# A change to a kernel

A Trainium2 kernel in Tile for eight cores. Each change is traced through the code before it is run; then its result is given, and at the end why.

## The inputs

From the reference program:

~~~python
D_MODEL = 1024
BATCH = 1
SEQ = 1024
DEPTH = 1
N_MIXERS = 3
N_POOL_LAYERS = len(range(0, DEPTH, N_MIXERS))
N_SC_LAYERS = len(range(1, DEPTH, N_MIXERS))
N_CF_LAYERS = len(range(2, DEPTH, N_MIXERS))
POOL_WINDOWS = (2, 4, 8, 16)
N_POOL_GROUPS = len(POOL_WINDOWS)
POOL_GROUP_DIM = D_MODEL // N_POOL_GROUPS
MAX_POOL = max(POOL_WINDOWS)
SHORT_CONV_WIDTH = 3
CONFORMER_KERNEL = 31
N_EXPERTS = 32
TOP_K = 4
EXPERT_DIM = D_MODEL
SWIGLU_LIMIT = 7.0
SWIGLU_ALPHA = 1.702
EXPERT_BLOCK = 128
DEEPNORM_ALPHA = (2.0 * DEPTH) ** 0.25
DEEPNORM_BETA = (8.0 * DEPTH) ** -0.25
LN_EPS = 1e-5
kernel_name = "hybrid_pool_shortconv_conformer_moe_deepnorm"
_drawn_inputs = setup_float32
def setup_float32(seed: int = 0) -> dict:
    key = jax.random.key(0)
    keys = iter(jax.random.split(key, 32))
    def nrm(shape, scale):
        return scale * jax.random.normal(next(keys), shape, jnp.float32)
    d, f = D_MODEL, EXPERT_DIM
    return {
        "x": nrm((BATCH, SEQ, d), 1.0),
        "pool_w": nrm((N_POOL_LAYERS, N_POOL_GROUPS, POOL_GROUP_DIM, POOL_GROUP_DIM),
                      DEEPNORM_BETA * POOL_GROUP_DIM ** -0.5),
        "pool_scale": 1.0 + nrm((N_POOL_LAYERS, d), 0.1),
        "sc_w_in": nrm((N_SC_LAYERS, d, 3 * d), d ** -0.5),
        "sc_conv_w": nrm((N_SC_LAYERS, SHORT_CONV_WIDTH, d), SHORT_CONV_WIDTH ** -0.5),
        "sc_w_out": nrm((N_SC_LAYERS, d, d), DEEPNORM_BETA * d ** -0.5),
        "cf_w_in": nrm((N_CF_LAYERS, d, 2 * d), d ** -0.5),
        "cf_b_in": nrm((N_CF_LAYERS, 2 * d), 0.02),
        "cf_dw_w": nrm((N_CF_LAYERS, CONFORMER_KERNEL, d), CONFORMER_KERNEL ** -0.5),
        "cf_dw_b": nrm((N_CF_LAYERS, d), 0.02),
        "cf_ln_g": 1.0 + nrm((N_CF_LAYERS, d), 0.02),
        "cf_ln_b": nrm((N_CF_LAYERS, d), 0.02),
        "cf_w_out": nrm((N_CF_LAYERS, d, d), DEEPNORM_BETA * d ** -0.5),
        "cf_b_out": nrm((N_CF_LAYERS, d), 0.02),
        "mix_ln_g": 1.0 + nrm((DEPTH, d), 0.02),
        "mix_ln_b": nrm((DEPTH, d), 0.02),
        "router_w": nrm((DEPTH, d, N_EXPERTS), d ** -0.5),
        "router_b": nrm((DEPTH, N_EXPERTS), 0.01),
        "moe_w_gu": nrm((DEPTH, N_EXPERTS, d, 2 * f), d ** -0.5),
        "moe_b_gu": nrm((DEPTH, N_EXPERTS, 2 * f), 0.02),
        "moe_w_dn": nrm((DEPTH, N_EXPERTS, f, d), DEEPNORM_BETA * f ** -0.5),
        "moe_b_dn": nrm((DEPTH, N_EXPERTS, d), 0.02),
        "ffn_ln_g": 1.0 + nrm((DEPTH, d), 0.02),
        "ffn_ln_b": nrm((DEPTH, d), 0.02),
    }
def setup_float32(seed=0):
    import zlib
    import numpy as np
    out = dict(_drawn_inputs(seed))
    spreads = {}
    factors = {'router_b': 3.529,
     'moe_b_gu': 8.0,
     'moe_b_dn': 6.427,
     'ffn_ln_g': 2.813,
     'ffn_ln_b': 2.909}
    for name, (base, spread) in spreads.items():
        noise = np.random.default_rng([zlib.crc32(name.encode()), seed]).standard_normal(out[name].shape)
        drawn = base * np.exp(spread * noise) if base else spread * noise
        out[name] = jnp.asarray(drawn.astype(out[name].dtype))
    for name, factor in factors.items():
        out[name] = (out[name] * factor).astype(out[name].dtype)
    return out
def setup_inputs():
    return {k: jnp.asarray(v).astype(jnp.bfloat16) for k, v in setup_float32(0).items()}
~~~

## The kernel

This version passes the check below.

~~~python
import numpy as np
import ml_dtypes
import concourse.bass as bass
from concourse import mybir
from concourse.libnrt import PhysicalAddress
from concourse.replica_groups import get_dma_mask_from_physical, logical_to_physical_core_id
BF = mybir.dt.bfloat16
F32 = mybir.dt.float32
I32 = mybir.dt.int32
U32 = mybir.dt.uint32
A = mybir.AluOpType
ACT = mybir.ActivationFunctionType
AX = mybir.AxisListType
ALPHA = 2.0 ** 0.25
EPS = 1e-5 / (ALPHA * ALPHA)
W = 256
EARLY_PIECES = 6
HELD_PIECES = 5
WARM0 = 5
WARM = 5
CELL = 32
GROUPS = [list(range(8))]
CUTS = (0, 4, 6, 8)
PIECES = ((1, 256, 512, ((1, 2), (3, 4, 5, 6, 7))), (1, 0, 256, ((1, 2, 3), (4, 5, 6, 7))),
          (0, 0, 512, ((1,), (2, 3), (4, 5, 6, 7))))
def input_shard_spec():
    ax = ("core_a", "core_b", "hbm")
    return {
        "moe_w_gu": (None, ax, None, None),
        "moe_b_gu": (None, ax, None),
        "moe_w_dn": (None, ax, None, None),
    }
def _band_tables():
    own = np.zeros((8, 128, 4, 128), np.float32)
    halo = np.zeros((8, 16, 4, 128), np.float32)
    s = np.arange(128)[:, None]
    q = np.arange(128)[None, :]
    for r in range(8):
        for g, w in enumerate((2, 4, 8, 16)):
            cnt = np.minimum(r * 128 + q + 1, w).astype(np.float32)
            own[r, :, g] = ((q - s >= 0) & (q - s < w)) / cnt - (q == s)
            if r:
                d = q + 16 - np.arange(16)[:, None]
                halo[r, :, g] = ((d >= 0) & (d < w)) / cnt
    return (own.reshape(8, 128, 512).astype(ml_dtypes.bfloat16),
            halo.reshape(8, 16, 512).astype(ml_dtypes.bfloat16))
def _consts():
    i = np.arange(128)
    c = np.zeros((128, 320), np.float32)
    c[:, :128] = np.eye(128)
    c[:, 128:256] = i[:, None] < i[None, :]
    c[:, 256:288] = np.arange(32)[None]
    c[:, 288:320] = np.arange(1, 33)[None]
    return c.astype(ml_dtypes.bfloat16)
def kernel(tc, ins, outs):
    nc = tc.nc
    out = outs[0]
    V, S, P, T, Y = nc.vector, nc.scalar, nc.gpsimd, nc.tensor, nc.sync
    x = ins["x"][0]
    band_own, band_halo = _band_tables()
    band = nc.inline_tensor(band_own, name="band")
    bandh = nc.inline_tensor(band_halo, name="bandh")
    cst = nc.inline_tensor(_consts(), name="cst")
    selt = nc.inline_tensor(np.repeat(np.eye(3), 128, axis=1).astype(ml_dtypes.bfloat16), name="selt")
    pid = Y.partition_id()
    with tc.sbuf_pool(name="per", bufs=1) as per:
        pools = [tc.sbuf_pool(name="wts", bufs=17), tc.sbuf_pool(name="act", bufs=2), tc.psum_pool(name="ps", bufs=2)]
        wts, act, ps = [c.__enter__() for c in pools]
        early_cm = tc.sbuf_pool(name="early", bufs=1)
        early = early_cm.__enter__()
        gub = [ps.tile([128, 2, W], F32, name=f"gub{i}", bufs=1) for i in range(2)]
        turn = [0]
        def bank(tag, shape, dt=F32):
            if tag == "gu":
                turn[0] ^= 1
                v = gub[turn[0]][:].rearrange("p a b -> p (a b)")[:, 0:int(np.prod(shape[1:]))]
                if len(shape) == 3:
                    v = v.rearrange("p (a b) -> p a b", a=shape[1])
                elif len(shape) == 4:
                    v = v.rearrange("p (a b c) -> p a b c", a=shape[1], b=shape[2])
                return v
            return ps.tile(shape, dt, name=tag + "_t", tag=tag)
        xall = [per.tile([128, 8, 512], BF, name=f"xall{h}") for h in range(2)]
        posl = per.tile([128, 8, 4], BF, name="posl")
        full = per.tile([128, 4], BF, name="full")
        most = per.tile([128, 8, 4], BF, name="most")
        over = per.tile([128, 8, 4], BF, name="over")
        overi = per.tile([1, 1], I32, name="overi")
        recv = [per.tile([128, 8, 32, 8], BF, name=f"recv{e}") for e in range(2)]
        recv2 = [per.tile([128, 8, 32, 4], BF, name=f"recv2_{i}") for i in range(2)]
        parts = list(zip(CUTS, CUTS[1:]))
        recv3 = [per.tile([128, 8, 32, b - a], BF, name=f"recv3_{a}") for a, b in parts]
        xo = early.tile([128, 1024], BF, name="xo")
        halo = early.tile([16, 1024], BF, name="halo")
        bt = early.tile([128, 4, 128], BF, name="bt")
        bth = early.tile([16, 4, 128], BF, name="bth")
        con = per.tile([128, 320], BF, name="con")
        wp = early.tile([128, 4, 2, 256], BF, name="wp")
        wr = early.tile([128, 8, 32], BF, name="wr")
        scb = early.tile([128, 4, 256], BF, name="scb")
        rsc = early.tile([128, 1024], BF, name="rsc")
        rmg = early.tile([1, 1024], BF, name="rmg")
        rmb = early.tile([1, 1024], BF, name="rmb")
        rb1 = early.tile([1, 32], BF, name="rb1")
        rows2 = per.tile([33, 1024], BF, name="rows2")
        bdn = per.tile([32, 1024], BF, name="bdn")
        bgu = per.tile([32, 256], BF, name="bgu")
        wz = per.tile([128, 512], BF, name="wz")
        ones1 = per.tile([128, 128], BF, name="ones1")
        V.memset(rsc[:], 0)
        V.memset(wz[:], 0)
        V.memset(ones1[:], 1.0)
        def load_wp(q, h):
            q.dma_start(out=wp[:, 2 * h:2 * h + 2], in_=ins["pool_w"][0, 2 * h:2 * h + 2].rearrange("g (k p) e -> p g k e", p=128))
        load_wp(S, 0)
        S.dma_start(out=rsc[0:1, :], in_=ins["pool_scale"][0:1, :])
        S.dma_start(out=con[:], in_=cst[:, :])
        Y.dma_start(out=xo[:], in_=x[bass.ds(pid * 128, 128), :])
        Y.dma_start(out=bt[:], in_=band[bass.ds(pid, 1)].rearrange("o p (g t) -> (o p) g t", g=4))
        hoff = ((pid + 7) % 8) * 128 + 112
        Y.dma_start(out=halo[:], in_=x[bass.ds(hoff, 16), :])
        Y.dma_start(out=bth[:], in_=bandh[bass.ds(pid, 1)].rearrange("o p (g t) -> (o p) g t", g=4))
        load_wp(Y, 1)
        P.dma_start(out=rmg[:], in_=ins["mix_ln_g"][0:1, :])
        P.dma_start(out=rmb[:], in_=ins["mix_ln_b"][0:1, :])
        P.dma_start(out=wr[:], in_=ins["router_w"][0].rearrange("(k p) e -> p k e", p=128))
        P.dma_start(out=rb1[:], in_=ins["router_b"][0:1, :])
        wgu = [[None] * 8 for _ in range(4)]
        wdn = [[None] * 4 for _ in range(4)]
        todo = [(e, n, q) for e in range(4) for n in (0, 1) for q in range(8 if n == 0 else 4)]
        def stream(k, after=None):
            for _ in range(min(k, len(todo))):
                e, n, q = todo.pop(0)
                src = ins[("moe_w_gu", "moe_w_dn")[n]][0, e].rearrange("(k p) f -> p k f", p=128)
                if (e, n) == (3, 1) and q > 1:
                    w = wts.tile([128, 8, 256], BF, name="wch", tag="w")
                    for lo, hi in ((0, 4), (4, 8)) if q == 2 else ((0, 2), (2, 4), (4, 6), (6, 8)):
                        i = Y.dma_start(out=w[:, lo:hi, :], in_=src[:, lo:hi, q * 256:(q + 1) * 256])
                elif (e, n, q) == (3, 1, 1):
                    w = wts.tile([128, 4, 512], BF, name="wch", tag="w")
                    for k in range(2):
                        i = Y.dma_start(out=w[:, 2 * k:2 * k + 2], in_=src[:, 4 + 2 * k:6 + 2 * k, 0:512])
                else:
                    w = wts.tile([128, 4, 512], BF, name="wch", tag="w")
                    i = Y.dma_start(out=w[:], in_=src[:, q % 2 * 4:q % 2 * 4 + 4, q // 2 * 512:(q // 2 + 1) * 512])
                if after is not None:
                    tc.add_manual_dep(i.ins, after.ins.name,
                                      mybir.DependencyInfo(mybir.DependencyClass.Sync, mybir.DependencyReason.DATA),
                                      reason="the exchange takes the DMA engines first")
                    after = None
                (wgu, wdn)[n][e][q] = w
        stream(EARLY_PIECES)
        Y.dma_start(out=bgu[:], in_=ins["moe_b_gu"][0].rearrange("e (f c) -> (e f) c", c=256))
        Y.dma_start(out=bdn[:], in_=ins["moe_b_dn"][0])
        Y.dma_start(out=rows2[0:1, :], in_=ins["ffn_ln_g"][0:1, :])
        Y.dma_start(out=rows2[32:33, :], in_=ins["ffn_ln_b"][0:1, :])
        ident = con[:, 0:128]
        tri = con[:, 128:256]
        iota0 = con[:, 256:288]
        iota1 = con[:, 288:320]
        mg = early.tile([128, 1024], BF, name="mg")
        mb = early.tile([128, 1024], BF, name="mb")
        fg = per.tile([128, 1024], BF, name="fg")
        fb = per.tile([128, 1024], BF, name="fb")
        hid = [[per.tile([128, 8, W], BF, name=f"hid{i}{j}") for j in range(3)] for i in range(2)]
        yb = [ps.tile([128, 2, W], F32, name=f"yb{i}", bufs=1) for i in range(2)]
        epst = per.tile([128, 1], F32, name="epst")
        dum = per.tile([128, 1], F32, name="dum")
        zer = per.tile([128, 36], BF, name="zer")
        def behind(instr, first):
            tc.add_manual_dep(instr.ins, first.ins.name,
                              mybir.DependencyInfo(mybir.DependencyClass.Sync, mybir.DependencyReason.DATA),
                              reason="later work must not hold up the exchange")
        def preload(f, after):
            S.activation(dum[:], after, f, bias=epst[:, 0:1], scale=0.0)
        order = tc.manual_schedule(engines={mybir.EngineType.PE, mybir.EngineType.Activation, mybir.EngineType.DVE})
        order.__enter__()
        def busy(n, src=None):
            wb = bank("gu", [128, 512])
            for _ in range(n):
                T.matmul(wb[:], lhsT=wz[:, 0:128], rhs=wz[:], start=True, stop=True)
        V.memset(epst[:], EPS)
        V.memset(zer[:], 0.0)
        for i in range(2):
            V.memset(yb[i][:], 0)
        preload(ACT.Sqrt, epst[:])
        busy(1)
        busy(WARM0)
        def spread_row(row, dst, h, bp):
            T.matmul(bp, lhsT=ones1[0:row.shape[0], :], rhs=row[:, h * 512:(h + 1) * 512], start=True, stop=True)
            S.copy(dst[:, h * 512:(h + 1) * 512], bp)
        for h in range(2):
            spread_row(rsc, scb[:].rearrange("p g e -> p (g e)"), h, bank("gu", [128, 512]))
        zts, zps = [], []
        def residual(h):
            zt = bank("disp", [128, 4, 128])
            for j in range(4):
                i = 4 * h + j
                T.matmul(zt[:, j, :], lhsT=xo[:, i * 128:(i + 1) * 128], rhs=ident, start=j == 0, stop=False, skip_group_check=True)
            z = bank("acc", [128, 512])
            T.matmul(z[:], lhsT=ident, rhs=xo[:, h * 512:(h + 1) * 512], start=True, stop=False, skip_group_check=True)
            zts.append(zt)
            zps.append(z)
        residual(0)
        dT = early.tile([128, 8, 128], BF, name="dT")
        dps = [yb[h][:].rearrange("p a (b c) -> p (a b) c", b=2) for h in range(2)]
        for i in range(8):
            T.matmul(dps[i // 4][:, i % 4, :], lhsT=xo[:, i * 128:(i + 1) * 128], rhs=bt[:, i // 2, :],
                     start=i % 4 == 0, stop=False, skip_group_check=True)
        for i in range(8):
            T.matmul(dps[i // 4][:, i % 4, :], lhsT=halo[:, i * 128:(i + 1) * 128], rhs=bth[:, i // 2, :],
                     start=False, stop=i % 4 == 3, skip_group_check=True)
        cps = bank("gu", [128, 2, 8])
        for j, r in enumerate((rmg, rmb)):
            for k in range(8):
                T.matmul(cps[:, j, k:k + 1], lhsT=r[:, k * 128:(k + 1) * 128], rhs=ones1[0:1, 0:1], start=True, stop=True)
        residual(1)
        gbc = early.tile([128, 2, 8], F32, name="gbc")
        gbb = early.tile([128, 2, 8], BF, name="gbb")
        wps = early.tile([128, 4, 2, 256], BF, name="wps")
        def scaled(h):
            gs = slice(2 * h, 2 * h + 2)
            V.tensor_tensor(wps[:, gs], wp[:, gs], scb[:, gs].unsqueeze(2).to_broadcast([128, 2, 2, 256]), A.mult)
        for h in range(2):
            S.activation(dT[:, 4 * h:4 * h + 4, :], dps[h], ACT.Identity, scale=1.0 / ALPHA)
        scaled(0)
        V.tensor_copy(gbc[:], cps[:])
        V.tensor_copy(gbb[:], gbc[:])
        scaled(1)
        gw = early.tile([128, 8, 32], F32, name="gw")
        wc = early.tile([128, 8, 32], F32, name="wc")
        wch = early.tile([128, 8, 32], BF, name="wch_hi")
        wcl = early.tile([128, 8, 32], BF, name="wch_lo")
        biasr = per.tile([128, 32], F32, name="biasr")
        P.tensor_tensor(gw[:], wr[:], gbc[:, 0, :].unsqueeze(2).to_broadcast([128, 8, 32]), A.mult)
        zhi = early.tile([128, 8, 128], BF, name="zhi")
        zlo = early.tile([128, 8, 128], BF, name="zlo")
        ast = per.tile([128, 2, 6], F32, name="ast")
        amv = per.tile([128, 2], F32, name="amv")
        rstd = per.tile([128, 1], F32, name="arstd")
        nmr = per.tile([128, 1], F32, name="anmr")
        def router_weights():
            gps = bank("gu", [128, 2, 32])
            for j in range(2):
                for k in range(8):
                    T.matmul(gps[:, j, :], lhsT=gbb[:, j, k:k + 1].to_broadcast([128, 128]), rhs=wr[:, k, :], start=k == 0, stop=j == 0 and k == 7)
            T.matmul(gps[:, 1, :], lhsT=ones1[0:1, :], rhs=rb1[:], start=False, stop=True)
            V.scalar_tensor_tensor(wc[:], gps[:, 0, :].unsqueeze(1).to_broadcast([128, 8, 32]), -1.0 / 1024, gw[:], A.mult, A.add)
            V.tensor_copy(biasr[:], gps[:, 1, :])
            P.tensor_copy(wch[:], wc[:])
            P.tensor_tensor(wcl[:], wc[:], wch[:], A.subtract)
        for h in range(2):
            zt, z = zts[h], zps[h]
            for gg in range(2):
                g = 2 * h + gg
                for k in range(2):
                    T.matmul(z[:, gg * 256:(gg + 1) * 256], lhsT=dT[:, 2 * g + k, :], rhs=wps[:, g, k, :],
                             start=False, stop=gg == 1 and k == 1, skip_group_check=True)
            for j in range(4):
                i = 4 * h + j
                g, eo = i // 2, (i % 2) * 128
                for k in range(2):
                    T.matmul(zt[:, j, :], lhsT=wps[:, g, k, eo:eo + 128], rhs=dT[:, 2 * g + k, :], start=False,
                             stop=j == 3 and k == 1, skip_group_check=True)
            V.bn_stats(ast[:, h, :], z[:])
            hs = slice(4 * h, 4 * h + 4)
            S.copy(zhi[:, hs, :], zt[:])
            if h:
                V.bn_aggr(amv[:], ast[:])
                S.activation(rstd[:], amv[:, 1:2], ACT.Sqrt, bias=epst[:, 0:1])
                mbp = [bank("gu", [128, 512]) for _ in range(2)]
            else:
                router_weights()
            spread_row(rmg, mg, h, yb[h][:].rearrange("p a b -> p (a b)"))
            V.tensor_tensor(zlo[:, hs, :], zt[:], zhi[:, hs, :], A.subtract)
        for h in range(2):
            T.matmul(mbp[h][:], lhsT=ones1[0:1, :], rhs=rmb[:, h * 512:(h + 1) * 512], start=True, stop=True)
        V.reciprocal(rstd[:], rstd[:])
        V.scalar_tensor_tensor(nmr[:], amv[:, 0:1], -1.0, rstd[:], A.mult, A.mult)
        lps = bank("disp", [128, 32])
        for i in range(8):
            for n, (l, r) in enumerate(((zhi, wch), (zhi, wcl), (zlo, wch))):
                T.matmul(lps[:], lhsT=l[:, i, :], rhs=r[:, i, :], start=i == 0 and n == 0, stop=i == 7 and n == 2)
        xh = [early.tile([128, 512], BF, name=f"xh{h}") for h in range(2)]
        xm = [per.tile([128, 512], BF, name=f"xm{h}") for h in range(2)]
        for h in range(2):
            S.activation(xh[h][:], zps[h][:], ACT.Identity, bias=nmr[:, 0:1], scale=rstd[:, 0:1])
            S.copy(mb[:, h * 512:(h + 1) * 512], mbp[h][:])
        lg = per.tile([128, 32], F32, name="lg")
        m8 = per.tile([128, 8], F32, name="m8")
        i8 = per.tile([128, 8], U32, name="i8")
        idf = per.tile([128, 4], F32, name="idf")
        eq = per.tile([128, 4, 32], BF, name="eq")
        mask = per.tile([128, 32], BF, name="mask")
        pos1 = per.tile([128, 32], BF, name="pos1")
        V.scalar_tensor_tensor(lg[:], lps[:], rstd[:, 0:1], biasr[:], A.mult, A.add)
        V.max(m8[:], lg[:])
        V.max_index(i8[:], m8[:], lg[:])
        V.tensor_copy(idf[:], i8[:, 0:4])
        V.tensor_tensor(eq[:], iota0.unsqueeze(1).to_broadcast([128, 4, 32]), idf[:].unsqueeze(2).to_broadcast([128, 4, 32]), A.is_equal)
        with nc.allow_low_precision("0/1 sums"):
            V.tensor_reduce(mask[:], eq[:].rearrange("p k e -> p e k"), AX.X, A.add)
        pps = bank("gu", [128, 32])
        T.matmul(pps[:], lhsT=tri, rhs=mask[:], start=True, stop=True)
        V.tensor_tensor(xh[0][:], xh[0][:], mg[:, 0:512], A.mult)
        V.tensor_tensor(xm[0][:], xh[0][:], mb[:, 0:512], A.add)
        V.scalar_tensor_tensor(pos1[:], pps[:], 1.0, mask[:], A.add, A.mult)
        V.tensor_tensor(xh[1][:], xh[1][:], mg[:, 512:1024], A.mult)
        xready = V.tensor_tensor(xm[1][:], xh[1][:], mb[:, 512:1024], A.add)
        with tc.collective(replica_groups=GROUPS, shared_outs=[posl[:], xall[0][:], xall[1][:]], sems=6) as cc:
            n = cc.remote_dma_broadcast_einops(posl[:], pos1[:], remote_sem=cc.sems[0], local_sem=cc.sems[3], rearrange="R p (S e) -> S p R e")
            n0 = cc.remote_dma_broadcast_einops(xall[0][:], xm[0][:], remote_sem=cc.sems[1], local_sem=cc.sems[4], repeat="R p f -> S p R f")
            n1 = cc.remote_dma_broadcast_einops(xall[1][:], xm[1][:], remote_sem=cc.sems[2], local_sem=cc.sems[5], repeat="R p f -> S p R f")
            cc.wait_inc(cc.sems[0], n, acquire=[posl[:]])
            cc.wait_inc(cc.sems[1], n0, acquire=[xall[0][:]])
            cc.wait_inc(cc.sems[2], n1, acquire=[xall[1][:]])
            cc.wait_inc(cc.sems[3], n, acquire_for_writing=[pos1[:]])
            cc.wait_inc(cc.sems[4], n0, acquire_for_writing=[xm[0][:]])
            cc.wait_inc(cc.sems[5], n1, acquire_for_writing=[xm[1][:]])
        stream(len(todo) - HELD_PIECES, xready)
        for i in range(2):
            for j in range(1, 3):
                behind(P.memset(hid[i][j][:], 0), xready)
        nm = per.tile([128, 1], F32, name="nm")
        ex = per.tile([128, 4], F32, name="ex")
        sm = per.tile([128, 1], F32, name="sm")
        gq = early.tile([128, 4, 32], F32, name="gq")
        gate = per.tile([128, 32], F32, name="gate")
        gateb = per.tile([128, 32], BF, name="gateb")
        selT = per.tile([128, 4, 2, 128], BF, name="selT")
        rsel = per.tile([128, 4, 8, 32], BF, name="rsel")
        pe = pos1[:].rearrange("p (s e) -> p e s", e=4).unsqueeze(3).to_broadcast([128, 4, 8, 32])
        ge = gateb[:].rearrange("p (s e) -> p e s", e=4).unsqueeze(3).to_broadcast([128, 4, 8, 32])
        io = iota1.unsqueeze(1).unsqueeze(1).to_broadcast([128, 4, 8, 32])
        V.tensor_scalar(nm[:], m8[:, 0:1], -1.0, None, A.mult)
        S.activation(ex[:], m8[:, 0:4], ACT.Exp, bias=nm[:, 0:1], accum_out=sm[:])
        V.tensor_tensor(rsel[:], pe, io, A.is_equal)
        rowps = []
        for i in range(2):
            for h in range(2):
                bp = yb[h][:].rearrange("p a b -> p (a b)") if i else bank("disp", [128, 512])[:]
                T.matmul(bp, lhsT=ones1[32 * i:32 * i + 1, :], rhs=rows2[32 * i:32 * i + 1, h * 512:(h + 1) * 512], start=True, stop=True)
                rowps.append(bp)
        mk = per.tile([128, 8, 4], BF, name="mk")
        V.tensor_scalar(mk[:], posl[:], 0.0, None, A.is_gt)
        V.scalar_tensor_tensor(mk[:], posl[:], 32.0, mk[:], A.is_le, A.mult)
        V.reciprocal(sm[:], sm[:])
        V.tensor_scalar(ex[:], ex[:], sm[:, 0:1], 1.0 / ALPHA, A.mult, A.mult)
        preload(ACT.Silu, sm[:])
        for k in range(4):
            S.copy((fg, fb)[k // 2][:, (k % 2) * 512:(k % 2 + 1) * 512], rowps[k])
        ops = bank("gu", [128, 9, 4])
        T.matmul(ops[:], lhsT=ones1[:], rhs=zer[:].rearrange("p (a b) -> p a b", b=4), start=True, stop=False, skip_group_check=True)
        for c in range(8):
            T.matmul(ops[:, c + 1:9, :], lhsT=ones1[:], rhs=mk[:, c:c + 1, :].to_broadcast([128, 8 - c, 4]),
                     start=False, stop=c == 7, skip_group_check=True)
        offi = per.tile([1, 4, 9], I32, name="offi")
        V.tensor_tensor(gq[:], eq[:], ex[:].unsqueeze(2).to_broadcast([128, 4, 32]), A.mult)
        V.tensor_copy(offi[:], ops[0:1].rearrange("o c e -> o e c"))
        V.tensor_scalar(offi[:, :, 8:9], offi[:, :, 8:9], 1.0, None, A.max)
        V.tensor_reduce(gate[:], gq[:].rearrange("p k e -> p e k"), AX.X, A.add)
        both = (mybir.EngineType.DVE, mybir.EngineType.Activation)
        trio = both + (mybir.EngineType.PE,)
        sdisp = per.tile([128, 4, 8, 32], BF, name="sdisp")
        def make_disp(e):
            V.tensor_tensor(sdisp[:, e], posl[:, :, e:e + 1].to_broadcast([128, 8, 32]),
                            iota1.unsqueeze(1).to_broadcast([128, 8, 32]), A.is_equal)
        make_disp(0)
        V.tensor_copy(gateb[:], gate[:])
        V.tensor_tensor(rsel[:], rsel[:], ge, A.mult)
        bps = bank("gu", [128, 2, 32])
        for u in range(2):
            T.matmul(bps[:, u, :], lhsT=bgu[:].rearrange("a (c u) -> a u c", u=2)[:, u, :], rhs=ident[:32, :32], start=True, stop=True)
        bg = per.tile([128, 32], F32, name="bg")
        bu1 = per.tile([128, 32], F32, name="bu1")
        V.tensor_copy(bg[:], bps[:, 0, :])
        V.tensor_scalar(bu1[:], bps[:, 1, :], 1.0, 1.0 / 1.702, A.add, A.mult)
        gt = bank("disp", [32, 128], BF)
        T.transpose(gt[:], gateb[:], ident)
        gts = per.tile([32, 128], BF, name="gts")
        S.copy(gts[:], gt[:])
        acc = [bank("acc", [128, 512]) for _ in range(2)]
        for h in range(2):
            T.matmul(acc[h][:], lhsT=ident, rhs=xm[h][:], start=True, stop=False, skip_group_check=True)
        early_cm.__exit__(None, None, None)
        late_cm = tc.sbuf_pool(name="late", bufs=1, reuse_waits="tile")
        late = late_cm.__enter__()
        zall = [late.tile([128, 8, 512], BF, name=f"zall{h}") for h in range(2)]
        def gather_rows(e):
            out = []
            for h in range(2):
                tp = bank("disp", [128, 8, 128], BF)
                for d in range(8):
                    T.transpose(tp[:, d, :], recv[e][:, 4 * h:4 * h + 4, :, d].rearrange("p s j -> p (s j)"), ident)
                ys = act.tile([128, 8, 128], BF, name="ys")
                (S.copy if h else V.tensor_copy)(ys[:], tp[:])
                out.append(ys)
            return out
        def add_rows(e, rows_):
            for h in range(2):
                for q in range(2):
                    T.matmul(acc[q][:], lhsT=selT[:, e, h, :], rhs=rows_[h][:, 4 * q:4 * q + 4, :].rearrange("p a b -> p (a b)"),
                             start=False, stop=e == 3 and h == 1, skip_group_check=True)
        def load_offsets(e):
            _, offs = nc.values_load_multi_w_load_instructions(
                offi[0:1, e, 0:8], engines=both, min_val=0, max_val=W - 32,
                skip_runtime_bounds_check_because="a sum of at most 7 cell counts, each at most 32")
            _, (n,) = nc.values_load_multi_w_load_instructions(
                offi[0:1, e, 8:9], engines=trio, min_val=1, max_val=W,
                skip_runtime_bounds_check_because="a sum of 8 cell counts, each at most 32, and at least 1")
            one = [(1, n), (1, 1), (1, 1), (1, 1)]
            four = [(1, n), (W, 2), (1, 1), (1, 1)]
            i = 2 * (e % 2)
            regs = {}
            T.move_shape([T.shape_register(i)], [one])
            for eng in (V, S):
                eng.move_shape([eng.shape_register(i), eng.shape_register(i + 1)], [one, four])
            for eng in (T, V, S):
                regs[eng] = (eng.shape_register(i), eng.shape_register(i + 1))
            return offs, regs
        def dispatch(e, half, q, tag="disp"):
            dp = bank(tag, [128, 4, 4, 32])
            for cc in range(4):
                for d in range(4):
                    T.matmul(dp[:, cc, d, :], lhsT=xall[q][:, 4 * half + cc, d * 128:(d + 1) * 128],
                             rhs=sdisp[:, e, 4 * half + cc, :], start=True, stop=True)
            return dp
        def place(dps, offs, xa, half, ccs, qs=(0, 1)):
            for cc in ccs:
                for q in qs:
                    (S.copy if q else V.tensor_copy)(xa[q][:, :, bass.ds(offs[4 * half + cc], 32)], dps[q][:, cc])
        def new_xa():
            return [act.tile([128, 4, W], BF, name=f"xa{q}") for q in range(2)]
        def turn_rows(src, h, ds, tp):
            for k, d in enumerate(ds):
                T.transpose(tp[:, k, :], src[:, 4 * h:4 * h + 4, :, d].rearrange("p s j -> p (s j)"), ident)
        def end_rows(src, h, ds, tp, name, eng):
            n = len(ds)
            for k, d in enumerate(ds):
                rows = src[:, 4 * h:4 * h + 4, :, d].rearrange("p s j -> p (s j)")
                if tp is None:
                    tp = bank("disp", [128, n, 128], BF)[:]
                T.transpose(tp[:, k, :], rows, ident)
            ys = late.tile([128, n, 128], BF, name=name)
            eng(ys[:], tp)
            return ys
        def add_cols(e, h, rows_, lo, hi, last=False):
            for q in range(2):
                a, b = max(lo, 4 * q), min(hi, 4 * q + 4)
                if a < b:
                    T.matmul(acc[q][:, (a - 4 * q) * 128:(b - 4 * q) * 128], lhsT=selT[:, e, h, :],
                             rhs=rows_[:, a - lo:b - lo, :].rearrange("p a b -> p (a b)"), start=False,
                             stop=last, skip_group_check=True)
        ycc = tc.collective(replica_groups=GROUPS, shared_outs=[r[:] for r in recv + recv2 + recv3 + zall + [most]], sems=12 + len(parts))
        cc = ycc.__enter__()
        def to_owners(i, dst, src):
            n = cc.remote_dma_broadcast_einops(dst[:], src[:], remote_sem=cc.sems[i], rearrange="R p S j d -> S p R j d")
            cc.wait_inc(cc.sems[i], n, acquire=[dst[:]])
            return cc.last_trigger
        ring = [yb[0], yb[1], gub[0], gub[1]]
        def next_bank():
            ring.append(ring.pop(0))
            return ring[-1][:]
        offs, regs = load_offsets(0)
        xa = new_xa()
        got = [dispatch(0, half, 0, "gu") for half in range(2)]
        for half in range(2):
            place([got[half]] * 2, offs, xa, half, range(4), (0,))
        tp = bank("disp", [128, 8, 128], BF)
        for e in range(4):
            for h in range(2):
                T.transpose(tp[:, 2 * e + h, :], rsel[:, e, 4 * h:4 * h + 4, :].rearrange("p s j -> p (s j)"), ident)
        S.copy(selT[:].rearrange("p e h t -> p (e h) t"), tp[:])
        for h in range(2):
            T.matmul(acc[h][:], lhsT=gts[:], rhs=bdn[:, h * 512:(h + 1) * 512], start=False, stop=False,
                     skip_group_check=True)
        busy(WARM)
        got = [dispatch(0, half, 1) for half in range(2)]
        for half in range(2):
            place([got[half]] * 2, offs, xa, half, range(4), (1,))
        for e in range(1, 4):
            make_disp(e)
        V.tensor_reduce(full[:], posl[:].rearrange("p c e -> p e c"), AX.X, A.max)
        n = cc.remote_dma_broadcast_einops(most[:], full[:], remote_sem=cc.sems[11 + len(parts)], repeat="R p e -> S p R e")
        cc.wait_inc(cc.sems[11 + len(parts)], n, acquire=[most[:]])
        for e in range(4):
            cur = offs
            p1, v1, v4, s1, s4 = regs[T][0], *regs[V], *regs[S]
            gm, um, sg = hid[e % 2]
            def gate_up(f, gp, ks):
                wv = [wgu[e][f // 2 * 2 + h][:, :, f % 2 * 256:f % 2 * 256 + 256].rearrange("p k (f u) -> p k u f", u=2) for h in range(2)]
                for u in range(2):
                    for k in ks:
                        T.matmul(gp[:, u, :].shape_from_register(p1), lhsT=wv[k // 4][:, k % 4, u, :],
                                 rhs=xa[k // 4][:, k % 4, 0:W].shape_from_register(p1), start=u == 0 and k == 0,
                                 stop=u == 1 and k == 7, skip_group_check=True)
            def multiply(q, v):
                u = um[:, q] if q.stop - q.start == 2 else um[:, q.start, :]
                V.tensor_scalar(u.shape_from_register(v), u.shape_from_register(v), -6.0 / 1.702, 8.0 / 1.702, A.max, A.min)
                return V.tensor_tensor(gm[:, q], sg[:, q], um[:, q], A.mult)
            owed = None
            ahead = []
            if e == 0:
                ahead = [next_bank() for _ in range(4)]
                for f in range(4):
                    gate_up(f, ahead[f], range(4))
            for f in range(8):
                if f < len(ahead):
                    gp = ahead[f]
                    gate_up(f, gp, range(4, 8))
                elif (e, f) == (3, 6):
                    ahead = [None] * 6 + [next_bank() for _ in range(2)]
                    gp = ahead[f]
                    for i in (6, 7):
                        gate_up(i, ahead[i], range(4))
                    g1 = end_rows(recv2[0], 1, range(4), None, "ga1", V.tensor_copy)
                    g0 = end_rows(recv2[0], 0, range(4), None, "ga0", S.copy)
                    gate_up(f, gp, range(4, 8))
                else:
                    gp = next_bank()
                    gate_up(f, gp, range(8))
                col = e * 8 + f
                gate = V.tensor_scalar(gm[:, f, :].shape_from_register(v1), gp[:, 0, :].shape_from_register(v1), bg[:, col:col + 1], 7.0, A.add, A.min)
                S.activation(um[:, f, :].shape_from_register(s1), gp[:, 1, :].shape_from_register(s1), ACT.Identity,
                             bias=bu1[:, col:col + 1], scale=1.0 / 1.702)
                if owed is not None:
                    multiply(*owed)
                    owed = None
                if e == 1 and f == 6:
                    V.tensor_scalar(over[:], most[:], float(CELL), None, A.is_gt)
                    op = bank("disp", [128, 32])
                    T.matmul(op[:], lhsT=ones1[:], rhs=over[:].rearrange("p r e -> p (r e)"), start=True, stop=True)
                    with nc.allow_low_precision("an integer"):
                        V.tensor_reduce(overi[:], op[0:1, :], AX.X, A.max)
                if e == 2 and f == 0:
                    got = gather_rows(0)
                if (e, f) in ((2, 2), (3, 1)):
                    add_rows(e - 2, got)
                if e < 3 and f == 1:
                    offs, regs = load_offsets(e + 1)
                    nxa = new_xa()
                if e < 3 and f in (2, 4):
                    dps_ = [dispatch(e + 1, f // 4, q) for q in range(2)]
                if e < 3 and 2 <= f <= 5:
                    place(dps_, offs, nxa, f // 4, (0, 1) if f % 2 == 0 else (2, 3))
                if f in (1, 3, 5):
                    q = slice(f - 1, f + 1)
                    S.activation(sg[:, q].shape_from_register(s4), gm[:, q].shape_from_register(s4), ACT.Silu, scale=1.702)
                    owed = q, v4
                elif f > 5:
                    S.activation(sg[:, f, :].shape_from_register(s1), gm[:, f, :].shape_from_register(s1), ACT.Silu, scale=1.702)
                    owed = slice(f, f + 1), v1
            done = multiply(*owed)
            if e == 3:
                behind(to_owners(3, recv2[1], y2[1]), done)
            if e < 3:
                xa = nxa
            if e == 2:
                y2 = [late.tile([128, 8, 32, 4], BF, name=f"y2_{i}") for i in range(2)]
            elif e < 2:
                yS = act.tile([128, 8, 32, 8], BF, name="yS")
            else:
                y3 = [late.tile([128, 8, 32, b - a], BF, name=f"y3_{a}") for a, b in parts]
            def weight(d2, f, dd):
                if e == 3 and d2 > 1:
                    return wdn[e][d2][:, f, dd * 128:(dd + 1) * 128]
                return wdn[e][d2 // 2 * 2 + f // 4][:, f % 4, (d2 % 2 * 2 + dd) * 128:(d2 % 2 * 2 + dd + 1) * 128]
            def project(d2, fs, stop, dds=(0, 1)):
                for dd in dds:
                    for f in fs:
                        T.matmul(yp[d2][dd].shape_from_register(p1), lhsT=weight(d2, f, dd),
                                 rhs=gm[:, f, :].shape_from_register(p1), start=dd == dds[0] and f == 0,
                                 stop=stop and dd == dds[-1] and f == 7, skip_group_check=True)
            def spread(d2, eng):
                src = yp[d2][2]
                for c in range(8):
                    if e == 2:
                        dst = y2[d2 // 2][:, c, :, 2 * (d2 % 2):2 * (d2 % 2) + 2]
                    elif e < 2:
                        dst = yS[:, c, :, 2 * d2:2 * d2 + 2]
                    else:
                        i = [i for i, (a, b) in enumerate(parts) if a <= 2 * d2 < b][0]
                        dst = y3[i][:, c, :, 2 * d2 - parts[i][0]:2 * d2 - parts[i][0] + 2]
                    i = eng(dst.rearrange("p j d -> p d j"), src[:, :, bass.ds(cur[c], 32)])
                return i
            yp = []
            for _ in range(4):
                t = next_bank()
                yp.append((t[:, 0, :], t[:, 1, :], t))
            if e == 3:
                add_cols(2, 1, g1, 0, 4)
                add_cols(2, 0, g0, 0, 4)
                preload(ACT.Sqrt, sg[:, 7, 0:1])
            for lo, hi in ((0, 4), (4, 7)) if e < 3 else ((0, 4), (4, 6), (6, 7)):
                for d2 in range(2):
                    project(d2, range(lo, hi), False)
            if e == 3:
                project(2, range(4), False)
            for d2 in range(2):
                project(d2, (7,), True)
                placed = spread(d2, S.copy if d2 else V.tensor_copy)
            if e == 2:
                stream(HELD_PIECES, placed)
            if e < 3:
                for d2 in range(2, 4):
                    project(d2, range(4), False)
                for d2 in range(2, 4):
                    project(d2, range(4, 8), True)
                    spread(d2, S.copy if d2 % 2 else V.tensor_copy)
            else:
                to_owners(4, recv3[0], y3[0])
                project(2, range(4, 8), True)
                spread(2, S.copy)
                to_owners(5, recv3[1], y3[1])
                t = yb[0][:]
                yp[3] = (yp[3][0], t[:, 0, :], None)
                for fs in (range(2), range(2, 4), range(4, 6)):
                    for dd in range(2):
                        project(3, fs, False, (dd,))
                for dd in range(2):
                    project(3, range(6, 8), True, (dd,))
                    for c in range(8):
                        (S.copy if dd else V.tensor_copy)(y3[2][:, c, :, dd], yp[3][dd][:, bass.ds(cur[c], 32)])
                to_owners(6, recv3[2], y3[2])
            if e < 2:
                to_owners(e, recv[e], yS)
            if e == 2:
                to_owners(2, recv2[0], y2[0])
                got = gather_rows(1)
        fst = late.tile([128, 2, 6], F32, name="fst")
        def stats(i):
            V.bn_stats(fst[:, i, :], acc[i][:])
        def eighths(b):
            return b[:].rearrange("p a b -> p (a b)").bitcast(BF).rearrange("p (a b) -> p a b", b=128)
        g1 = end_rows(recv2[1], 1, range(4), None, "gb1", V.tensor_copy)
        g0 = end_rows(recv2[1], 0, range(4), None, "gb0", S.copy)
        a1 = end_rows(recv3[0], 1, range(4), eighths(yb[1])[:, 0:4], "a1", V.tensor_copy)
        a0 = end_rows(recv3[0], 0, range(4), eighths(gub[0])[:, 0:4], "a0", S.copy)
        add_cols(2, 1, g1, 4, 8)
        b1 = end_rows(recv3[1], 1, range(2), None, "b1", V.tensor_copy)
        b0 = end_rows(recv3[1], 0, range(2), None, "b0", S.copy)
        add_cols(3, 1, a1, 0, 4)
        add_cols(3, 0, a0, 0, 4, True)
        c1 = end_rows(recv3[2], 1, range(2), eighths(yb[0])[:, 0:2], "c1", V.tensor_copy)
        stats(0)
        c0 = end_rows(recv3[2], 0, range(2), eighths(gub[1])[:, 0:2], "c0", S.copy)
        add_cols(2, 0, g0, 4, 8)
        add_cols(3, 1, b1, 4, 6)
        add_cols(3, 0, b0, 4, 6, True)
        add_cols(3, 1, c1, 6, 8)
        add_cols(3, 0, c0, 6, 8, True)
        stats(1)
        fmv = late.tile([128, 2], F32, name="fmv")
        frs = late.tile([128, 1], F32, name="frs")
        fnm = late.tile([128, 1], F32, name="fnm")
        zu = [late.tile([128, 256], BF, name=f"zu{q}") for q in range(2)]
        zo = late.tile([128, 1024], BF, name="zo")
        V.bn_aggr(fmv[:], fst[:])
        S.activation(frs[:], fmv[:, 1:2], ACT.Sqrt, bias=epst[:, 0:1])
        def centre(q):
            c = slice(512 + q * 256, 768 + q * 256)
            V.scalar_tensor_tensor(zu[q][:], acc[1][:, q * 256:(q + 1) * 256], fmv[:, 0:1], fg[:, c], A.subtract, A.mult)
        def finish(q):
            V.scalar_tensor_tensor(zo[:, 512 + q * 256:768 + q * 256], zu[q][:], frs[:, 0:1],
                                   fb[:, 512 + q * 256:768 + q * 256], A.mult, A.add)
        S.activation(fnm[:], fmv[:, 0:1], ACT.Identity, scale=-1.0)
        centre(1)
        V.reciprocal(frs[:], frs[:])
        S.activation(fnm[:], fnm[:], ACT.Identity, scale=frs[:, 0:1])
        S.activation(zo[:, 0:512], acc[0][:], ACT.Identity, bias=fnm[:, 0:1], scale=frs[:, 0:1])
        finish(1)
        centre(0)
        finish(0)
        V.tensor_tensor(zo[:, 0:512], zo[:, 0:512], fg[:, 0:512], A.mult)
        V.tensor_tensor(zo[:, 0:512], zo[:, 0:512], fb[:, 0:512], A.add)
        for t in (y2[1], *y3):
            P.memset(t[:, 0, 0, 0:1], 0.0)
        order.__exit__(None, None, None)
        _, (again,) = nc.values_load_multi_w_load_instructions(
            overi[0:1, 0:1], min_val=0, max_val=128, skip_runtime_bounds_check_because="a count of partitions")
        last = 4 + len(parts)
        for arm in tc.SwitchCoreId([mybir.EngineType.Pool], n=128):
            rank = arm.logical % 8
            first = arm.logical - rank
            to = PhysicalAddress.from_phys(logical_to_physical_core_id(first, arm.node_id_4), node_id=arm.node_id_4)
            def engines(r):
                return get_dma_mask_from_physical(logical_to_physical_core_id(first + r, arm.node_id_4), to.phys)
            for p, (h, a, b, groups) in enumerate(PIECES) if rank else ():
                i = [rank in group for group in groups].index(True) + sum(len(q[3]) for q in PIECES[:p])
                cc.remote_dma(zall[h][:, rank, a:b], zo[:, h * 512 + a:h * 512 + b], remote_sem=cc.sems[last + i], pid=to.pnc,
                              routing_id=to.rid, dma_engine_mask=engines(rank))
            if rank == 0:
                i = last
                for h, a, b, groups in PIECES:
                    for group in groups:
                        cc.wait_inc(cc.sems[i], sum(engines(r).bit_count() for r in group),
                                    acquire=[zall[h][:, r, a:b] for r in group])
                        i += 1
        with tc.If(pid == 0):
            rows = out[0][:, :].rearrange("(r p) c -> p r c", p=128)
            for p, lo, hi in ((0, 0, 0), (1, 0, 0), (0, 1, 2), (0, 3, 7), (2, 0, 0), (1, 1, 3), (1, 4, 7), (2, 1, 1),
                              (2, 4, 7), (2, 2, 3)):
                h, a, b, _ = PIECES[p]
                which = slice(lo, hi + 1)
                a, b = h * 512 + a, h * 512 + b
                Y.dma_start(out=rows[:, which, a:b],
                            in_=zall[h][:, which, a - h * 512:b - h * 512] if lo else zo[:, a:b].unsqueeze(1))
        ycc.__exit__(None, None, None)
        late_cm.__exit__(None, None, None)
        for c in reversed(pools):
            c.__exit__(None, None, None)
        with tc.If(again > 0):
            _dense(tc, ins, out, per, xall, xm, gateb, gts, bdn, ident, bg, bu1, fg, fb, epst)
def _dense(tc, ins, out, per, xall, xm, gateb, gts, bdn, ident, bg, bu1, fg, fb, epst):
    nc = tc.nc
    V, S, P, T = nc.vector, nc.scalar, nc.gpsimd, nc.tensor
    with tc.sbuf_pool(name="sum", bufs=1) as keep:
        part = keep.tile([128, 8, 1024], BF, name="part")
        with tc.sbuf_pool(name="dense", bufs=1) as sb, tc.psum_pool(name="dps", bufs=2) as pp:
            total = sb.tile([128, 8, 1024], F32, name="total")
            gsend = sb.tile([128, 32], BF, name="gsend")
            gates = sb.tile([128, 8, 4], BF, name="gates")
            V.tensor_copy(gsend[:], gateb[:])
            with tc.collective(replica_groups=GROUPS, shared_outs=[gates[:]], sems=1) as cc:
                n = cc.remote_dma_broadcast_einops(gates[:], gsend[:], remote_sem=cc.sems[0], rearrange="R p (S e) -> S p R e")
                cc.wait_inc(cc.sems[0], n, acquire=[gates[:]])
            gf = sb.tile([128, 8, 4], F32, name="gf")
            V.tensor_copy(gf[:], gates[:])
            xT = sb.tile([128, 8, 1024], BF, name="xT")
            for c in range(8):
                tp = pp.tile([128, 8, 128], BF, name="tp")
                for k in range(8):
                    T.transpose(tp[:, k, :], xall[k // 4][:, c, k % 4 * 128:(k % 4 + 1) * 128], ident)
                V.tensor_copy(xT[:, :, c * 128:(c + 1) * 128], tp[:])
            hid = sb.tile([128, 8, 1024], BF, name="hid")
            for e in range(4):
                wg_src = ins["moe_w_gu"][0, e].rearrange("(k p) f -> p k f", p=128)
                wd_src = ins["moe_w_dn"][0, e].rearrange("(k p) f -> p k f", p=128)
                for g in range(4):
                    wg = sb.tile([128, 8, 512], BF, name="wg")
                    P.dma_start(out=wg[:], in_=wg_src[:, :, g * 512:(g + 1) * 512])
                    for fi in range(2):
                        f = 2 * g + fi
                        col = e * 8 + f
                        wv = wg[:, :, fi * 256:(fi + 1) * 256].rearrange("p k (f u) -> p k u f", u=2)
                        for t in range(2):
                            ts = slice(t * 512, (t + 1) * 512)
                            pg = [pp.tile([128, 512], F32, name=f"pg{u}") for u in range(2)]
                            for u in range(2):
                                for k in range(8):
                                    T.matmul(pg[u][:], lhsT=wv[:, k, u, :], rhs=xT[:, k, ts], start=k == 0, stop=k == 7)
                            gm = sb.tile([128, 512], BF, name="gm")
                            um = sb.tile([128, 512], BF, name="um")
                            sg = sb.tile([128, 512], BF, name="sg")
                            V.tensor_scalar(gm[:], pg[0][:], bg[:, col:col + 1], 7.0, A.add, A.min)
                            S.activation(um[:], pg[1][:], ACT.Identity, bias=bu1[:, col:col + 1], scale=1.0 / 1.702)
                            S.activation(sg[:], gm[:], ACT.Silu, scale=1.702)
                            V.tensor_scalar(um[:], um[:], -6.0 / 1.702, 8.0 / 1.702, A.max, A.min)
                            V.tensor_tensor(hid[:, f, ts], sg[:], um[:], A.mult)
                for d in range(2):
                    ds = slice(d * 512, (d + 1) * 512)
                    wd = sb.tile([128, 8, 512], BF, name="wd")
                    P.dma_start(out=wd[:], in_=wd_src[:, :, ds])
                    for c in range(8):
                        py = pp.tile([128, 512], F32, name="py")
                        for f in range(8):
                            T.matmul(py[:], lhsT=hid[:, f, c * 128:(c + 1) * 128], rhs=wd[:, f, :], start=f == 0, stop=f == 7)
                        if e == 0:
                            V.tensor_scalar(total[:, c, ds], py[:], gf[:, c, e:e + 1], None, A.mult)
                        else:
                            V.scalar_tensor_tensor(total[:, c, ds], py[:], gf[:, c, e:e + 1], total[:, c, ds], A.mult, A.add)
            V.tensor_copy(part[:], total[:])
        with tc.sbuf_pool(name="own", bufs=1) as sb, tc.psum_pool(name="ops", bufs=2) as pp:
            mine = sb.tile([128, 8, 1024], BF, name="mine")
            rows = sb.tile([128, 8, 1024], BF, name="rows")
            z = sb.tile([128, 1024], F32, name="z")
            zb = sb.tile([128, 1024], BF, name="zb")
            st = sb.tile([128, 2, 6], F32, name="st")
            mv = sb.tile([128, 2], F32, name="mv")
            rs = sb.tile([128, 1], F32, name="rs")
            with tc.collective(replica_groups=GROUPS, shared_outs=[mine[:], rows[:]], sems=2) as cc:
                n = cc.remote_dma_broadcast_einops(mine[:], part[:], remote_sem=cc.sems[0], rearrange="R p S d -> S p R d")
                cc.wait_inc(cc.sems[0], n, acquire=[mine[:]])
                for h in range(2):
                    hs = slice(h * 512, (h + 1) * 512)
                    pb = pp.tile([128, 512], F32, name="pb")
                    T.matmul(pb[:], lhsT=gts[:], rhs=bdn[:, hs], start=True, stop=True)
                    V.tensor_tensor(z[:, hs], pb[:], xm[h][:], A.add)
                for r in range(8):
                    V.tensor_tensor(z[:], z[:], mine[:, r, :], A.add)
                for h in range(2):
                    V.bn_stats(st[:, h, :], z[:, h * 512:(h + 1) * 512])
                V.bn_aggr(mv[:], st[:])
                S.activation(rs[:], mv[:, 1:2], ACT.Sqrt, bias=epst[:, 0:1])
                V.reciprocal(rs[:], rs[:])
                V.tensor_scalar(z[:], z[:], mv[:, 0:1], rs[:, 0:1], A.subtract, A.mult)
                V.tensor_tensor(z[:], z[:], fg[:], A.mult)
                V.tensor_tensor(zb[:], z[:], fb[:], A.add)
                n = cc.remote_dma_broadcast_einops(rows[:], zb[:], remote_sem=cc.sems[1], repeat="R p f -> S p R f")
                cc.wait_inc(cc.sems[1], n, acquire=[rows[:]])
            P.dma_start(out=out[0].rearrange("(r p) c -> p r c", p=128), in_=rows[:])
~~~

## The check

Each version is built for the chip and then run in the instruction-level simulator with its race detector on. The run must end, and the outputs must be finite and agree with the reference within bounds. A version can fail by a data race, a semaphore race, a deadlock, NaN or inf, wrong values, a read of memory that it has not written, or a refusal by the build. The simulator fills memory that was never written with NaN and refuses most reads of bytes that still belong to an earlier tile. Tile gives a tile its slot at its first write; tiles of one tag take their slots in the order in which the code first writes them, while other ready work may be reordered; a deadlock over slots is found when the kernel is built.

## Change 1, to the kernel above

~~~diff
--- before.py
+++ after.py
@@ -612,8 +612,7 @@
                 project(2, range(4, 8), True)
                 spread(2, S.copy)
                 to_owners(5, recv3[1], y3[1])
-                t = yb[0][:]
-                yp[3] = (yp[3][0], t[:, 0, :], None)
+                yp[3] = (yp[3][0], bank("disp", [128, W]), None)
                 for fs in (range(2), range(2, 4), range(4, 6)):
                     for dd in range(2):
                         project(3, fs, False, (dd,))
@@ -633,7 +632,7 @@
         def eighths(b):
             return b[:].rearrange("p a b -> p (a b)").bitcast(BF).rearrange("p (a b) -> p a b", b=128)
         g1 = end_rows(recv2[1], 1, range(4), None, "gb1", V.tensor_copy)
-        g0 = end_rows(recv2[1], 0, range(4), None, "gb0", S.copy)
+        g0 = end_rows(recv2[1], 0, range(4), eighths(yb[0])[:, 0:4], "gb0", S.copy)
         a1 = end_rows(recv3[0], 1, range(4), eighths(yb[1])[:, 0:4], "a1", V.tensor_copy)
         a0 = end_rows(recv3[0], 0, range(4), eighths(gub[0])[:, 0:4], "a0", S.copy)
         add_cols(2, 1, g1, 4, 8)
~~~

### Trace

1. Hunk 1: `yp[3] = (yp[3][0], t[:, 0, :], None)`, with `t = yb[0][:]`, becomes `bank("disp", [128, W])`. It touches PSUM tag `disp` (two slots), the second output column of d2=3 for e=3, and its copies into `y3[2]`. Hunk 2: the "gb0" transposes go to `eighths(yb[0])[:, 0:4]` instead of a `disp` tile. It touches the yb[0] bank and shifts the tag order. No semaphore index changes.

2. Which banks does e=3 hold? The ring starts as yb0, yb1, gub0, gub1. Calls to `next_bank` before yp of e=3: e=0 makes 4+4+4=12, e=1 and e=2 make 12 each, e=3 makes 6+2=8 in the gate phase. The total 44 is a multiple of 4, so yp[0..3] = yb0, yb1, gub0, gub1. The old dd=1 output therefore sat in yb0; the new one sits in its own disp bank, while dd=0 stays in gub1.

3. Do the accumulation flags hold in the new bank? `project(3, fs, False, (dd,))` gives `start=dd == dds[0] and f == 0`, true for dd=1 at f=0. Per the Trainium skill's PSUM page, that clears the bits of the whole bank; no other open group is in this bank. f=1..7 then accumulate, and the stop falls at f=7. The sum is sound over the columns it names.

4. Which columns does it name? The output is `yp[d2][dd].shape_from_register(p1)`, with p1 set by `one = [(1, n), (1, 1), (1, 1), (1, 1)]`. Only columns 0..n-1 are written, where n is entry 8 of `offi`, the sum of the eight cell counts.

5. Which columns are read? `yp[3][dd][:, bass.ds(cur[c], 32)]` for c=0..7 always reads 32 columns. Cell c holds columns cur[c]..cur[c]+count-1. With 128 tokens, top 4 of 32 experts, a mean cell holds 16. Taking counts of 16 throughout: n=128, cur[0]=0 reads 0..31, cur[3]=48 reads 48..79, cur[7]=112 reads 112..143. Columns 128..143 were not produced by any matmul of this tile. In general the last read reaches n-count7+32, beyond n whenever the last cell holds fewer than 32.

6. Did the old buffer cover this overrun? yb[0] is one tile for the kernel, `V.memset(yb[i][:], 0)` writes all of it, and later matmuls leave finite leftovers. Reading past n returned stale values of the same tile, and `rsel` zeroes those rows later. gub1, still used for dd=0, is likewise one lasting tile, filled by 512-column matmuls such as `busy`. So the dd=0 copy stays legal.

7. Does anything fill the disp tile past n? Between `bank("disp", [128, W])` and the copies, the only writers are the `project(3, ...)` calls, all shaped by p1. No memset or full-width matmul touches it. The slot last held a transposes tile such as "ga1" or "ga0" from e=3, f=6: [128,4,128] bf16 = 1024 bytes, the same bytes as 256 fp32 columns. Columns 128..143 are bytes 512..575, inside that old tile. The check refuses most reads of bytes that still belong to an earlier tile, a copy's among them, so the S.copy at c=7 (and possibly c=6) trips it.

8. Is the tag order a slot deadlock? Disp order is ga1, ga0, new yp tile, gb1, b1, b0. The new tile waits for the copy of ga1, long issued; b1 waits for the `S.copy` of dd=1 or for the copy of gb1, depending on which slot it takes, and both are issued before. No cycle shows.

9. Is hunk 2 sound? yb0 was last read by the d2=0 spread, before. gb0's four bf16 transposes fill 1 KiB with aligned 128-element runs, all of what is read. c1 reuses `eighths(yb[0])[:, 0:2]` after gb0's `S.copy`; the same tile yb[0] gives Tile the write-after-read edge, and a0 and b0 follow on ScalarE without a loop. This closes.

10. Is the operand form legal? `bank("disp", ...)` returns a tile without `[:]`, and `.shape_from_register` is called on it; elsewhere it is only called on slices. The printed lines do not show whether a bare tile has that method, so a build refusal stays a smaller possibility.

11. Weighing: the overrun of step 5 happens on any schedule where the last cell holds under 32 tokens on any core, practically certain. It meets a tile not written there. Values would be harmless after `rsel`, but the read itself is refused. The forecast is a read of another tile's leftover bytes, with a build refusal second.

Verdict before the run: it reads memory that it has not written, or goes out of bounds (chance of passing: 7 in 100).

### Result

The version read memory that it had not written, or went out of bounds.

~~~text
concourse.bass_interp.WorkerFailure: Worker process crashed during simulation: 2 (exit code 1), 3 (exit code 1), 4 (exit code 1), 7 (exit code 1), 8 (exit code 1)
Worker 2 raised RuntimeError: Attempt to read data for psum tensor disp_t_2173 (id: 37) accessed memory that's potentially conflicting with
- disp_t_2047 (line 82, id: 35)
(The other workers' errors are in this exception's `raised`, and on stderr.)
~~~

## Trying a fix

Steps 4, 5 and 7 found it: `disp_t_2173` (id 37) is the new `bank("disp", [128, W])`, read past its n written columns over bytes of `disp_t_2047` (id 35), likely "ga1". A repair must write all W columns before `project`; zeroing keeps the bank.

~~~diff
--- before.py
+++ after.py
@@ -613,5 +613,7 @@
                 spread(2, S.copy)
                 to_owners(5, recv3[1], y3[1])
-                yp[3] = (yp[3][0], bank("disp", [128, W]), None)
+                t = bank("disp", [128, W])
+                V.memset(t[:], 0)
+                yp[3] = (yp[3][0], t[:], None)
                 for fs in (range(2), range(2, 4), range(4, 6)):
                     for dd in range(2):
~~~

The memset owns all 256 fp32 columns, and the offsets are capped at W - 32, so every 32-column read stays inside written bytes. The `start` of dd=1 clears bits, not the zeros. The memset waits only for the old slot's copy, issued far earlier, so no slot cycle shows. Space and semaphore counts are unchanged. The remaining risk is a fault in hunk 2 that the crash hid, and its reuse of `yb[0]` looks ordered. Chance of passing: 90 in 100.

The patched version passed the check.

The passing run confirms that zeroing all W columns before `project` closes the fault with both hunks kept; it was not run on a chip. The patch cures it: the dd=1 copies now read only bytes written in their own tile. The try's "must" was too strong: keeping `yb[0]` would have removed the fault as well. The patch adds one DVE write, for which the dd=1 matmuls wait. Hunk 2 was run only together with hunk 1, so alone it is not proven. The code shows no other place to mend, since dd=0 stays in the lasting gub1.

## Why change 1 failed

The rule is the checker's: it refuses most reads of a tile that touch bytes that still belong to an earlier tile, these copies' among them, whatever becomes of the values later. Before the change, the over-wide read stayed inside `yb[0]`, one lasting tile filled by `V.memset(yb[i][:], 0)`.

A chip would likely be unharmed: the leftovers are finite bf16 pairs, finite as fp32 too, and land in rows where `rsel` is zero. That is read from the code; a chip was not run.

The trace in hindsight. The deciding steps 4 to 7 hold. Recounted: 12+12+12+8=44, so yp[0] is yb0 and yp[3] gub1; columns 128..143 are bytes 512..575. Step 5's counts of 16 were assumed, with the general form n-count7+32 beside them. Step 7 left "ga1" or "ga0" open; "ga1" stays likely. The doubt of step 10, a bare tile with `.shape_from_register`, is settled: the failing version was built and simulated. Steps 8 and 9 rested on code reading. The build bears out step 8 in that it found no deadlock over slots, and the patched version ran to the end with gb0 and c1 sharing yb[0], which bears out step 9 in that version.

To carry over. When a buffer that is written to a run-time width but read in fixed windows moves from a lasting, fully initialised tile to a pooled slot, check who wrote the columns past the run-time width in that tile.
